# A change to a kernel

A Trainium2 kernel in raw Bass. Each change is traced through the code before it is run; then its result is given, and at the end why.

## The inputs

From the reference program:

~~~python
D_MODEL = 2048
BATCH = 1
SEQ = 256
DEPTH = 1
D_MIX = D_MODEL
D_LRU = D_MIX // 2
D_RWKV = D_MIX - D_LRU
LRU_HEADS = 8
LRU_HEAD_DIM = D_LRU // LRU_HEADS
CONV_WIDTH = 4
LRU_C = 8.0
RWKV_HEAD_DIM = 64
RWKV_HEADS = D_RWKV // RWKV_HEAD_DIM
DECAY_LORA = 64
AAA_LORA = 64
GATE_LORA = 160
RWKV_COLS = 3 * D_RWKV + DECAY_LORA + AAA_LORA + GATE_LORA
IN_COLS = 2 * D_LRU + RWKV_COLS
PEER_HEADS = 8
PEER_NKEYS = 128
PEER_EXPERTS = PEER_NKEYS * PEER_NKEYS
PEER_DQ = 256
PEER_DHALF = PEER_DQ // 2
PEER_TOPK = 16
PEER_BLOCK = 128
NORM_EPS = 1e-6
GN_EPS = 64e-5
kernel_name = "hybrid_rglru_rwkv7_peer"
~~~

The reference program's inputs, by name, type and shape:

~~~text
x: float32 [1, 256, 2048]
norm1_g: float32 [1, 2048]
w_in: float32 [1, 2048, 5408]
conv_w: float32 [1, 4, 1024]
conv_b: float32 [1, 1024]
lru_wa: float32 [1, 8, 128, 128]
lru_ba: float32 [1, 1024]
lru_wi: float32 [1, 8, 128, 128]
lru_bi: float32 [1, 1024]
lru_lambda: float32 [1, 1024]
rwkv_mu: float32 [1, 3360]
rwkv_w0: float32 [1, 1024]
rwkv_w2: float32 [1, 64, 1024]
rwkv_a0: float32 [1, 1024]
rwkv_a2: float32 [1, 64, 1024]
rwkv_g2: float32 [1, 160, 1024]
rwkv_k_k: float32 [1, 1024]
rwkv_k_a: float32 [1, 1024]
rwkv_r_k: float32 [1, 16, 64]
rwkv_lnx_w: float32 [1, 1024]
rwkv_lnx_b: float32 [1, 1024]
w_out: float32 [1, 2048, 2048]
norm2_g: float32 [1, 2048]
peer_wq: float32 [1, 2048, 2048]
peer_keys: float32 [1, 8, 2, 128, 128]
peer_u: float32 [1, 16384, 2048]
peer_v: float32 [1, 16384, 2048]
normf_g: float32 [2048]
~~~

## The kernel

This version passes the check below. Parts that the changes do not touch are left out, as marked.

~~~python
from contextlib import ExitStack
import numpy as np
import concourse.bass as bass
from concourse import mybir
F32 = mybir.dt.float32
F32R = mybir.dt.float32r
U32 = mybir.dt.uint32
BF16 = mybir.dt.bfloat16
ALU = mybir.AluOpType
ACT = mybir.ActivationFunctionType
AX_X = mybir.AxisListType.X
P = 128
SEQ = 256
NT2 = SEQ // P
D = 2048
KC = D // P
PIECE = 1024
# ... lines 18 to 21 left out
CHUNK = 64
# ... lines 23 to 30 left out
COLS = {}
# ... lines 32 to 38 left out
def w_in_order():
    def group(g):
        return [(kind, 2 * g + c) for kind in "rkv" for c in range(2)]
    lru = [(kind, c) for c in range(CT) for kind in ("xb", "gate")]
# ... lines 43 to 46 left out
ORDER = w_in_order()
# ... lines 48 to 55 left out
T_U = T_Q + N_Q
# ... lines 57 to 62 left out
U_FIRST = 65
DD = 1472
DS = D - DD
N_V_COLS = (PIECE, DD - PIECE)
V_CUTS = (0, 512, 1024, DD, D)
TOK4 = 4
LAST_TOKENS = (slice(0, 64), slice(64, SEQ))
N_TOK4 = SEQ // TOK4
S_LAG = 6
BC_TOK = 8
N_BC = SEQ // BC_TOK
N_GATHER = 6
V_RAWS, V_HIS = 4, 3
V_FIRST, V_EVERY = 10, 6
N_ONEJ, N_ONEI, N_ONEG = 4, 10, 4
N_FIRST, N_CAST = 4, 4
PICKS = HEADS * TOPK
SHIFTED = [t for t, (kind, _) in enumerate(ORDER) if kind in ("lora", "r", "k", "v")]
MU = {t: {"r": 0, "k": CT, "v": 2 * CT, "lora": 3 * CT}[ORDER[t][0]] + ORDER[t][1] for t in SHIFTED}
MARKS = [range(9, 18), range(18, 27), range(27, 36), range(36, N_IN)]
RWKV_JOBS = ["zw", "za", "gate", "ss", "kb", "bsum", "vt", "bt", "kt",
             "m1_0", "m1_1", "m0_0", "m0_1", "m3_0", "m3_1", ]
for _lv in range(1, 6):
# ... lines 86 to 109 stand in the diff
    names += [("x2", i, i) for i in range(8)]
    for t in range(N_Q):
        names.append(("tile", T_Q + t, (T_Q + t) % 2))
        names.append(("sub", t, 2 + t % 4))
    for t in range(N_U):
        names.append(("tile", T_U + t, t % NR))
    for i in range(3):
        names.append(("idx", i, NR + i))
    names += [("peer", i, i) for i in range(8)]
    uses, plan = [0] * 8, {}
    for name, i, bank in names:
        plan[name, i] = (bank, uses[bank])
        uses[bank] += 1
    return plan
PLAN = psum_plan()
def full_counts():
    counts, out = [0] * 8, {}
    for (name, i), (bank, _) in PLAN.items():
# ... lines 128 to 132 left out
def hybrid_layer_kernel(nc, a, out):
    ctx = ExitStack()
    with ctx:
        sems = {}
        def sem(name):
            if name not in sems:
                sems[name] = ctx.enter_context(nc.semaphore(name))
            return sems[name]
# ... lines 141 to 143 left out
        def place(name, shape, dt=F32):
            size = 4 * int(np.prod(shape[1:]))
            t = at(name, shape, dt, base[0])
            base[0] += (size + 31) // 32 * 32
            return t
        raw_at = base[0]
        raw = [place(f"raw{i}", [P, PIECE]) for i in range(NR)]
        lo = [at(f"lo{i}", [P, PIECE], F32R, raw_at + 4 * PIECE * i) for i in range(NR)]
        hi = [place(f"hi{i}", [P, PIECE], F32R) for i in range(NR)]
        hT_at = base[0]
        hT = place("hT", [P, 2, KC, SEQ], F32R)
        hT_hi, hT_lo = hT[:, 0], hT[:, 1]
        cols_at = base[0]
        cols = place("cols", [P, NCOL])
        ident = place("ident", [P, P])
        iota = place("iota", [P, P])
        scal = place("scal", [P, 64])
# ... lines 161 to 163 left out
        diag = [at(f"diag{i}", [P, P], F32, idx_at + o) for i, o in enumerate((448, 2080))]
        mshift_at = base[0]
        mshift = [place(f"mshift{i}", [P, 1 + SEQ]) for i in range(2)]
# ... lines 167 to 171 left out
        def ar(name, first, shape, dt=F32):
            assert first + int(np.prod(shape[1:])) * (2 if dt == BF16 else 4) // 4 <= ARENA_F, name
            return at(name, shape, dt, ARENA + 4 * first)
        Zq = ar("Zq", 0, [P, N_QUAD, SEQ, 4])
        f = [0]
        def nx(name, shape, dt=F32):
            t = ar(name, f[0], shape, dt)
            f[0] += int(np.prod(shape[1:]))
            return t
        blk_t = nx("blk", [P, P])
        blk = blk_t[:, :]
        masks = nx("masks", [P, N_MASK - 1, CHUNK])
        mU, m0, m0T = masks[:, 0:2], masks[:, 2], masks[:, 3]
        idc = nx("idc", [P, CHUNK])
        idcb = nx("idcb", [P, CHUNK], BF16)
        d0scan = nx("d0scan", [P, 8 * 65])
        wa2 = nx("wa2", [P, D_LRU])
        g2 = nx("g2", [P, 2, D_LRU])
        wai = nx("wai", [P, 2, CT, P])
        xc = nx("xc", [P, CT, SEQ])
        gate = nx("gate", [P, CT, SEQ])
        yR_hi = nx("yR_hi", [P, CT, SEQ], F32R)
        yR_lo = nx("yR_lo", [P, CT, SEQ], F32R)
        rkv = [nx(f"rkv{i}", [P, 3, 2, SEQ]) for i in range(2)]
        lora = nx("lora", [P, 3, SEQ])
        group_at = f[0]
        w65 = nx("w65", [P, 8, 65])
        aT = nx("aT", [P, 2, SEQ])
        inv_at = f[0]
        iP = nx("iP", [P, 2, SEQ])
        kk = nx("kk", [P, 2, SEQ])
        k2 = nx("k2", [P, 2, SEQ])
        bb = nx("bb", [P, 2, SEQ])
        sq = nx("sq", [P, 2, SEQ])
        gT = nx("gT", [P, 2, SEQ])
        P65 = nx("P65", [P, 8, 65])
        ARt = nx("ARt", [P, 2, 2, SEQ])
        ym_at = f[0]
        bt = nx("bt", [P, 2, SEQ])
        kt = nx("kt", [P, 2, SEQ])
        rk = nx("rk", [P, 2, SEQ])
        bon = nx("bon", [P, 2, SEQ])
        Vt = nx("Vt", [P, 2, NT2, P])
        Bt = nx("Bt", [P, 2, NT2, P])
# ... lines 216 to 222 stand in the diff
        Tm, TT = TmTT[:, 0], TmTT[:, 1]
# ... lines 224 to 230 stand in the diff
        x_sb = ar("x_sb", group_at, [P, NT2, D])
        x_sq = ar("x_sq", group_at + 4096, [P, NT2, D])
        yL_hi = ar("yL_hi", group_at, [P, CT, SEQ], F32R)
        yL_lo = ar("yL_lo", group_at + 2048, [P, CT, SEQ], F32R)
        lr = ar("lr", group_at + 4096, [P, CT, SEQ])
        li = ar("li", group_at + 6144, [P, CT, SEQ])
        la = ar("la", group_at + 8192, [P, CT, SEQ])
        lt = ar("lt", group_at + 10240, [P, CT, SEQ])
        x2 = ar("x2", 0, [P, NT2, D])
        x2_sq = ar("x2_sq", 4096, [P, 8, 512])
        keysT = ar("keysT", 20480, [P, 2 * HEADS, NKEY])
        TK = TOPK_TILE * SEQ
        qT = [ar(f"qT{i}", TK + i * SEQ, [P, SEQ]) for i in range(2)]
        tk_s = ar("tk_s", TK + 512, [P, P])
        tk_cand = ar("tk_cand", TK + 640, [P, TOPK, TOPK])
        tk_cand2 = ar("tk_cand2", TK + 896, [P, TOPK * TOPK])
# ... lines 247 to 266 left out
        oneG = [at(f"oneG{i}", [P, TOK4, P], F32, raw_at + o)
                for i, o in enumerate((51200, 53248, 69632, 71680))]
# ... lines 269 to 286 left out
        sums = ar("sums", 0, [P, NT2, DS])
# ... lines 288 to 291 left out
        ps = ctx.enter_context(nc.psum_tensor("ps", [P, 8, 512], F32))
# ... lines 293 to 322 left out
        def col(name, i=0, n=1):
            first = COLS[name][0] + i
# ... lines 325 to 334 left out
        def bank(name, i):
            return ps[:, PLAN[name, i][0]]
        def freed(name, i):
            return free[PLAN[name, i][0]]
        def wait_full(eng, name, i):
            b, n = PLAN[name, i]
            if name == "tile":
                eng.wait_ge(mm_done, 2 * i + 2)
            else:
                eng.wait_ge(full[b], FULLS[name, i])
# ... lines 345 to 348 left out
        def wait_read(eng, name, i):
            b, n = PLAN[name, i]
            eng.wait_ge(free[b], n + 1)
# ... lines 352 to 358 left out
        def dest(t):
            kind, c = ORDER[t]
# ... lines 361 to 364 left out
        def _(sync):
            xv = a["x"].rearrange("o (t p) d -> p (o t) d", p=P)
            for t in range(NT2):
                for q in range(2):
                    part = slice(PIECE * q, PIECE * q + PIECE)
                    sync.dma_start(x_sb[:, t, part], xv[:, t, part]).then_inc(sem(f"x_in{t}_{q}"), 16)
                if t == 0:
                    sync.dma_start(ident[:, :], a["consts"][:, 0:P]).then_inc(sem("ident_in"), 16)
# ... lines 373 to 434 left out
            for q in range(6):
# ... lines 436 to 440 left out
                first, end = V_CUTS[j], D if j == 3 else V_CUTS[j + 1] + (512 if j == 0 else 0)
                src = sums[:, t] if j == 3 else xg[:, :] if t and j == 0 else xr[:, t, first:end]
                sync.dma_start(outv[:, t, first:end], src).then_inc(sem("out_sent"), 16)
            sync.wait_ge(sem("out_sent"), 96)
        @block.gpsimd
        def _(pool):
# ... lines 447 to 453 left out
            pool.dma_start(blk, a["consts"][:, 2 * P:3 * P]).then_inc(sem("blk_in"), 16)
            for q in range(2):
                rows = slice(CHUNK * q, CHUNK * q + CHUNK)
                pool.dma_start(masks[rows, :, :], a["consts"][rows, 3 * P:m_end].rearrange(
                    "p (m q) -> p m q", q=P)[:, :, rows]).then_inc(sem(f"masks_in{q}"), 16)
# ... lines 459 to 525 left out
            for k in range(NT2 * PICKS):
                gather(k)
                if k >= 128 and k % 8 == 0 and k < 192:
                    q = (k - 128) // 8
                    pool.wait_ge(sem("alo_done"), 6 + q // 2)
                    t, part = q // 4, slice(q % 4 * (DD // 4), (q % 4 + 1) * (DD // 4))
                    pool.dma_start(xr[:, t, part], x2_dram[:, t * D:(t + 1) * D][:, part]).then_inc(
# ... lines 533 to 540 left out
        def _(act):
# ... lines 542 to 544 left out
            def hi_piece(n, it=0, step=2 * NR):
# ... lines 546 to 548 left out
                nc.scalar.activation(hi[n % NR][:, :], raw[n % NR][:, :], ACT.Copy).then_inc(hi_done, 1)
# ... lines 550 to 553 left out
            def squares(x, sq_out, cuts, wait_sum):
                for q, (t, j) in enumerate(SUM_ORDER):
                    wait_sum(q, t, j)
                    first, end = cuts[j], cuts[j + 1]
# ... lines 558 to 581 left out
            def result(t):
                kind, c = ORDER[t]
                wait_full(act, "tile", t)
                pb = bank("tile", t)[:, 0:SEQ]
                if kind == "xb":
                    if c:
                        act.wait_ge(sem("conv_done"), c)
                    nc.scalar.activation(xpad[:, 3:3 + SEQ], pb, ACT.Copy).then_inc(freed("tile", t), 1)
# ... lines 590 to 618 left out
            for g in range(GROUPS):
                marks = list(MARKS[g])
# ... lines 621 to 632 left out
                for c in range(2):
                    ins = nc.scalar.activation(
                        w65[:, 4 * c:4 * c + 4, 1:65],
                        bank("zw", g)[:, c * SEQ:(c + 1) * SEQ].rearrange("p (k t) -> p k t", t=CHUNK),
                        ACT.Tanh, scale=0.5, bias=hw0[:, 2 * g + c:2 * g + c + 1])
                ins.then_inc(freed("zw", g), 1)
# ... lines 639 to 642 left out
                ins.then_inc(freed("za", g), 1)
# ... lines 644 to 650 left out
                nc.scalar.activation(gT[:, :, :].rearrange("p c t -> p (c t)"), bank("gate", g),
                                     ACT.Copy).then_inc(freed("gate", g), 1)
                if 1 in ROOM[g]:
                    his(marks[0])
                act.wait_ge(sem("scan_done"), g + 1)
                nc.scalar.activation(iP[:, :, :].rearrange("p c (k t) -> p (c k) t", t=CHUNK),
                                     P65[:, :, 1:65], ACT.Exp, scale=0.5 * EXPM).then_inc(
                    sem("ip_done"), 1)
                act.wait_ge(sem("ip_done"), g + 1)
                nc.scalar.activation(P65[:, :, :], P65[:, :, :], ACT.Exp, scale=-0.5 * EXPM).then_inc(
                    sem("p_done"), 1)
                if 1 in ROOM[g]:
                    result(marks.pop(0) - 1)
                nc.scalar.activation(scal[:, 63:64], eps_c, ACT.Sqrt)
                wait_full(act, "ss", g)
                nc.scalar.activation(kn[:, :], bank("ss", g)[:, 0:8], ACT.Sqrt).then_inc(
                    freed("ss", g), 1)
                m(2)
                m(3)
                for name, dst in (("vt", Vt), ("bt", Bt), ("kt", Kt)):
                    wait_full(act, name, g)
                    nc.scalar.activation(dst[:, :, :, :].rearrange("p c k t -> p (c k t)"),
                                         bank(name, g), ACT.Copy).then_inc(freed(name, g), 1)
                m(4)
                for lv in range(1, 6):
                    for name, dst in (("t", Tm), ("tt", TT)):
                        for half in range(2):
                            job = f"{name}{lv}_{half}"
                            if (job, g) not in PLAN:
                                continue
                            wait_full(act, job, g)
                            nc.scalar.activation(
                                dst[:, 4 * half:4 * half + 4].rearrange("p a b -> p (a b)"),
# ... lines 684 to 693 stand in the diff
                        nc.scalar.activation(gsd[:, c // 2], gvar[:, c // 2], ACT.Sqrt, scale=1.0 / 64,
                                             bias=gneps_c).then_inc(sem("gsd_done"), 1)
                if g == GROUPS - 1:
                    result(N_IN - 1)
                act.wait_ge(sem("y_f32"), g + 1)
                nc.scalar.activation(yR_hi[:, 2 * g:2 * g + 2, :], yT[:, :, :], ACT.Copy).then_inc(
                    sem("yR_hi"), 1)
                assert not marks
            def hi_out(first, last):
                for n in range(first, last + 1):
                    hi_piece(2 * T_OUT + n)
            hi_out(2, 3)
            act.wait_ge(sem("yR_lo"), GROUPS)
            for c in range(CT):
                wait_full(act, "lru", c)
                nc.scalar.activation(lr[:, c], bank("lru", c)[:, 0:SEQ], ACT.Tanh, scale=0.5,
                                     bias=hba[:, c:c + 1])
                nc.scalar.activation(li[:, c], bank("lru", c)[:, SEQ:2 * SEQ], ACT.Tanh, scale=0.5,
                                     bias=hbi[:, c:c + 1]).then_inc(freed("lru", c), 1)
# ... lines 713 to 723 left out
            for h in range(2):
                act.wait_ge(sem("om_done"), h + 1)
                mine = lru_part(lt, h)
                nc.scalar.activation(mine, mine, ACT.Sqrt).then_inc(sem("om_root"), 1)
            hi_out(8, 11)
            for h in range(2):
                act.wait_ge(sem("yL_f32"), h + 1)
                nc.scalar.activation(lru_part(yL_hi, h), lru_part(lt, h), ACT.Copy).then_inc(
# ... lines 732 to 745 left out
            def scores_out(t):
                wait_full(act, "sub", t)
                nc.scalar.activation(sub[:, :, t, :], bank("sub", t)[:, 0:2 * P].rearrange(
                    "p (a b) -> p a b", a=2), ACT.Copy).then_inc(freed("sub", t), 1)
            for t in range(N_Q):
# ... lines 751 to 755 left out
                nc.scalar.activation(qT[t % 2][:, :], bank("tile", T_Q + t)[:, 0:SEQ], ACT.Copy).then_inc(
# ... lines 757 to 760 left out
            def scores_in(i, part=slice(0, SEQ)):
                wait_full(act, "tile", T_U + i)
                nc.scalar.activation(Zq[:, i // 4, part, i % 4], bank("tile", T_U + i)[:, part],
                                     ACT.Copy).then_inc(sem("z_in"), 1)
            for i in range(N_U):
# ... lines 766 to 782 left out
                if i == U_FIRST:
                    for q in range(3):
                        wait_full(act, "idx", q)
                        nc.scalar.activation(idxT[:, q], bank("idx", q)[:, 0:SEQ], ACT.Copy).then_inc(
                            freed("idx", q), 1)
            def v_hi(k):
# ... lines 789 to 792 left out
                nc.scalar.activation(vhi[i % V_HIS][:, cols_v], vraw[i % V_RAWS][:, cols_v],
                                     ACT.Copy).then_inc(hi_done, 1)
# ... lines 795 to 807 left out
            def gates_in(g):
                act.wait_ge(sem("gates_made"), g + 1)
                nc.scalar.activation(
                    Zq[:, :, TOK4 * g:TOK4 * g + TOK4, :].rearrange(
                        "p q t k -> p q (t k)").rearrange("p q (k t) -> p q k t", k=4),
                    gate_bank(g).rearrange("p (t q k) -> p q k t", t=TOK4, k=4), ACT.Copy).then_inc(
                    sem("gates_placed"), 1)
            def weights_turned(t):
                act.wait_ge(sem("wT_out"), t + 1)
                nc.scalar.activation(wT[:, t], sum_bank(t)[:, 0:P], ACT.Copy).then_inc(
# ... lines 818 to 840 left out
            def act_hi(q, part=slice(0, 4)):
                if q >= 2:
                    act.wait_ge(mm_done, 2 * T_V + 8 * (q - 1))
                nc.scalar.activation(
                    a_hi[q % 2][:, part, :].rearrange("p k (g t) -> p k g t", t=TOK4),
                    Zq[:, q].rearrange("p t k -> p (t k)").rearrange(
                        "p (g k t) -> p k g t", k=4, t=TOK4)[:, part], ACT.Copy).then_inc(
# ... lines 848 to 855 left out
            for k in range(2 * V_HIS, 2 * N_V):
                v_hi(k)
                done = k - 2 * V_HIS
# ... lines 859 to 878 left out
            for j in range(2):
                part = slice(512 * j, 512 * j + 512)
# ... lines 881 to 883 left out
        def _(dve):
            chain = [0]
            V = nc.vector
            def link(ins):
                chain[0] += 1
                ins.then_inc(sem("dve_chain"), 1)
                dve.wait_ge(sem("dve_chain"), chain[0])
# ... lines 891 to 893 left out
            def out_of(ins, name, i):
                ins.then_inc(freed(name, i), 1)
                wait_read(dve, name, i)
# ... lines 897 to 900 left out
            def ts(o, i, s1, s2, op0, op1=None):
                return V.tensor_scalar(o, i, s1, s2, op0, op1) if op1 is not None else \
                    V.tensor_scalar(o, i, s1, None, op0)
            def stt(o, i0, s, i1, op0, op1):
                return V.scalar_tensor_tensor(out=o, in0=i0, scalar=s, in1=i1, op0=op0, op1=op1)
            def diagonals(i):
                dve.wait_ge(sem("sd_done"), i)
                link(V.reciprocal(rs, sd))
                for t in range(NT2):
                    ts(diag[t][:, :], ident[:, :], rs[:, t:t + 1], None, ALU.mult).then_inc(
                        sem("diag_done"), 1)
            def sum_squares(i):
                dve.wait_ge(sem("squares_done"), 8 * i)
                V.tensor_reduce(ssq, ssq8.rearrange("p (t j) -> p t j", t=NT2), AX_X,
                                ALU.add).then_inc(sem("ssq_done"), 1)
            def turned_lo(job, gain):
                for j in range(8):
# ... lines 918 to 922 left out
                    ins.then_inc(freed(job, j), 1)
# ... lines 924 to 928 left out
            for t in range(NT2):
                dve.wait_ge(sem(f"x_in{t}_0"), 16)
# ... lines 931 to 934 left out
                V.tensor_tensor(ssq[:, t:t + 1], ssq8[:, 2 * t:2 * t + 1], ssq8[:, 2 * t + 1:2 * t + 2],
                                ALU.add).then_inc(sem("row_sum"), 1)
# ... lines 937 to 940 left out
                ts(diag[t][:, :], ident[:, :], rs[:, t:t + 1], None, ALU.mult).then_inc(
# ... lines 942 to 952 left out
            for q in range(2):
                rows = slice(CHUNK * q, CHUNK * q + CHUNK)
# ... lines 955 to 957 left out
            def result(t):
                kind, c = ORDER[t]
# ... lines 960 to 1000 left out
            def unit_rows(g, t):
                yd = y_tm[:, t].rearrange("p c (h i) -> p (c h) i", h=2)
# ... lines 1003 to 1010 left out
            for g in range(GROUPS):
                marks = list(MARKS[g])
# ... lines 1013 to 1043 left out
                out_of(ins, "kb", g)
                link(stt(bb[:, :, :], aT[:, :, :], 1.0, kk[:, :, :], ALU.add, ALU.mult))
                mark(V.tensor_tensor(bt[:, :, :], bb[:, :, :], iP[:, :, :], ALU.mult), "bk_done", g + 1)
                dve.wait_ge(sem("p_done"), g + 1)
                link(stt(ARt[:, 0].rearrange("p c (k t) -> p (c k) t", t=CHUNK),
                         kk[:, :, :].rearrange("p c (k t) -> p (c k) t", t=CHUNK), -2.0,
                         P65[:, :, 0:64], ALU.mult, ALU.mult))
                mark(V.tensor_tensor(ARt[:, 1].rearrange("p c (k t) -> p (c k) t", t=CHUNK),
                                     R.rearrange("p c (k t) -> p (c k) t", t=CHUNK),
                                     P65[:, :, 1:65], ALU.mult), "ar_done", g + 1)
                m(3)
                wait_full(dve, "bsum", g)
                out_of(V.tensor_tensor(bon[:, :, :].rearrange("p c t -> p (c t)"), bank("bsum", g),
                                       Vv.rearrange("p c t -> p (c t)"), ALU.mult), "bsum", g)
                def mask_b(mask, n):
                    return mask.unsqueeze(1).broadcast_to([P, n, CHUNK])
                def masked(job, dst):
                    return V.tensor_tensor(
                        dst, bank(job, g).rearrange("p (n w q) -> p n w q", n=4, w=2),
                        mU.unsqueeze(1).broadcast_to([P, 4, 2, CHUNK]), ALU.mult)
                for par in range(2):
                    mine = slice(4 * par, 4 * par + 4)
                    wait_full(dve, f"m1_{par}", g)
                    out_of(masked(f"m1_{par}", L1[:, mine]), f"m1_{par}", g)
                    wait_full(dve, f"m0_{par}", g)
                    out_of(V.tensor_tensor(
                        TT[:, mine, :], bank(f"m0_{par}", g)[:, 0:4 * CHUNK].rearrange(
                            "p (n q) -> p n q", n=4), mask_b(m0T, 4), ALU.mult), f"m0_{par}", g)
                    wait_full(dve, f"m3_{par}", g)
                    out_of(V.tensor_tensor(
                        Tm[:, mine, :], bank(f"m3_{par}", g)[:, 0:4 * CHUNK].rearrange(
                            "p (n q) -> p n q", n=4), mask_b(m0, 4), ALU.mult), f"m3_{par}", g)
                    both = TmTT[:, :, mine, :]
                    mark(V.tensor_tensor(both, both, idc[:, :].unsqueeze(1).unsqueeze(1).broadcast_to(
                        [P, 2, 4, CHUNK]), ALU.add), "first_inverse", 2 * g + par + 1)
                mid = marks.pop(0)
                for lv in range(1, 6):
                    for half in range(2):
                        job = f"y{lv}_{half}"
                        wait_full(dve, job, g)
                        out_of(V.tensor_tensor(Ym[:, 4 * half:4 * half + 4],
                                               bank(job, g)[:, 0:4 * CHUNK].rearrange(
                                                   "p (a q) -> p a q", a=4),
                                               mask_b(masks[:, 3 + lv], 4), ALU.mult), job, g)
                    if lv == 1:
                        for par in range(2):
                            wait_full(dve, f"m2_{par}", g)
                            out_of(masked(f"m2_{par}", L2[:, 4 * par:4 * par + 4]), f"m2_{par}", g)
                    elif lv < 4:
                        lo_piece(2 * mid + lv)
                    elif lv == 4:
# ... lines 1095 to 1122 stand in the diff
                    if c < 3:
                        m(6 + c)
                    if c == 2:
                        unit_rows(g, 0)
                los(marks[0])
                unit_rows(g, 1)
                dve.sem_inc(sem("y_rows_done"), 1)
                result(marks.pop(0) - 1)
                wait_full(dve, "yt", g)
                for c in range(2):
                    ins = ts(yT[:, c], bank("yt", g)[:, c * SEQ:(c + 1) * SEQ], cg("lnw", c),
                             cg("lnb", c), ALU.mult, ALU.add)
                out_of(ins, "yt", g)
                link(V.tensor_tensor(yT[:, :, :], yT[:, :, :], bon[:, :, :], ALU.add))
                mark(V.tensor_tensor(yT[:, :, :], yT[:, :, :], gT[:, :, :], ALU.mult), "y_f32", g + 1)
                dve.wait_ge(sem("yR_hi"), g + 1)
                mark(V.tensor_tensor(yR_lo[:, 2 * g:2 * g + 2, :], yT[:, :, :],
# ... lines 1140 to 1142 left out
            def lo_out(first, last):
                for n in range(first, last + 1):
                    lo_piece(2 * T_OUT + n)
            lo_out(2, 3)
            for h in range(2):
                wait_read(dve, "lru", LRU_HALF[h][-1])
                link(stt(lru_part(li, h), lru_part(li, h), 1.0, lru_part(xc, h), ALU.add, ALU.mult))
            lo_out(4, 5)
            for h in range(2):
                dve.wait_ge(sem("la_lt_done"), h + 1)
                link(V.tensor_tensor(lru_part(lr, h), lru_part(la, h), lru_part(la, h), ALU.mult))
                mark(stt(lru_part(lt, h), lru_part(lr, h), 1.0, lru_part(lt, h), ALU.add, ALU.mult),
# ... lines 1155 to 1158 left out
            for h in range(2):
                dve.wait_ge(sem("om_root"), h + 1)
                link(stt(lru_part(li, h), lru_part(li, h), 0.5, lru_part(lt, h), ALU.mult, ALU.mult))
                lo_out(8 + 2 * h, 8 + 2 * h)
                for c in LRU_HALF[h]:
                    link(V.tensor_tensor_scan(lr[:, c], la[:, c], li[:, c], 0.0, ALU.mult, ALU.add))
# ... lines 1165 to 1175 left out
            def add_rows(t, chunks):
                dve.wait_ge(mm_done, 2 * T_Q) if t else dve.wait_ge(sem("rows_out"), 1)
                for j in chunks:
                    xs = x2[:, t, j * 512:(j + 1) * 512]
                    V.tensor_tensor(xs, xs, bank("out", 4 * t + j), ALU.add).then_inc(
                        freed("out", 4 * t + j), 1)
            def norm_rows(t):
                dve.wait_ge(sem("squares_done"), 4 * t + 4)
                V.tensor_reduce(ssq[:, t:t + 1], ssq8[:, 4 * t:4 * t + 4], AX_X, ALU.add).then_inc(
# ... lines 1185 to 1187 left out
                ts(diag[t][:, :], ident[:, :], rs[:, t:t + 1], None, ALU.mult).then_inc(
# ... lines 1189 to 1194 left out
            def z_add(i, part=slice(0, SEQ), n=0):
                dve.wait_ge(sem("z_in"), i + n + 1)
                lo_part = slice(SEQ + part.start, SEQ + part.stop)
                V.tensor_tensor(Zq[:, i // 4, part, i % 4], bank("tile", T_U + i)[:, lo_part],
                                Zq[:, i // 4, part, i % 4], ALU.add).then_inc(freed("tile", T_U + i), 1)
# ... lines 1200 to 1246 left out
            steps.append(lambda: dve.sem_inc(sem("best_sub"), 1))
# ... lines 1248 to 1280 left out
            last = 2 * (T_U + U_FIRST) + 2
# ... lines 1282 to 1295 left out
            def one_hots(g):
                tok = slice(TOK4 * g, TOK4 * g + TOK4)
                for made, out_name, q, n in ((madeJ, "oneJ", 1, 3), (madeI, "oneI", 0, 2)):
                    if g >= n:
                        dve.wait_ge(sem(f"{out_name}_out{g % n}"), 16 * (g // n))
                    V.tensor_tensor(
                        made[g % n][:, :, :], idxT[:, q, tok].unsqueeze(2).broadcast_to([P, TOK4, P]),
                        iota[:, :].unsqueeze(1).broadcast_to([P, TOK4, P]), ALU.is_equal).then_inc(
# ... lines 1304 to 1323 left out
            def one_hot_jt(g):
# ... lines 1325 to 1331 left out
                ts(one_jt(g)[:, :, :], cast_tokens(g), p_number, None, ALU.is_equal).then_inc(
# ... lines 1333 to 1339 left out
            def summed(g):
                dve.wait_ge(sem("picks_chosen"), g + 1)
                V.tensor_reduce(wgt[:, TOK4 * g:TOK4 * g + TOK4],
                                pick_bank(g).rearrange("p (t i) -> p t i", t=TOK4), AX_X,
                                ALU.add).then_inc(sem("picks_summed"), 1)
# ... lines 1345 to 1348 left out
            for s in range(N_TOK4 + S_LAG):
# ... lines 1350 to 1353 left out
                if s % 2 == 0 and 4 <= s <= N_TOK4 + 2:
                    b = (s - 4) // 2
                    dve.wait_ge(sem("gelu_done"), b + 1)
                    part = slice(8 * b, 8 * b + 8)
                    V.tensor_tensor(wgt[:, part], wgt[:, part], idxT[:, 2, part], ALU.mult).then_inc(
# ... lines 1359 to 1387 left out
            for k in range(2 * V_HIS, 2 * N_V):
                v_lo(k)
                done = k - 2 * V_HIS
# ... lines 1391 to 1397 left out
            def add_dense(t, j):
                dve.wait_ge(mm_done, 2 * (T_V + N_V) - 1 + t)
                xs = xr[:, t, V_CUTS[j]:V_CUTS[j + 1]]
                V.tensor_tensor(xs, xs, ps[:, 3 * t + j, 0:V_CUTS[j + 1] - V_CUTS[j]], ALU.add).then_inc(
                    sem("xr_done"), 1)
            def row_sum(t):
                dve.wait_ge(sem("squares_done"), 8 + (5 if t == 0 else 8))
                V.tensor_reduce(ssq[:, t:t + 1], ssq8[:, 4 * t:4 * t + 4], AX_X, ALU.add).then_inc(
# ... lines 1406 to 1409 left out
            def scaled_out(t, xs, part):
                stt(xs, xs, rs[:, t:t + 1], gf[:, part], ALU.mult, ALU.mult).then_inc(
# ... lines 1412 to 1422 left out
            for j in range(2):
                part = slice(512 * j, 512 * j + 512)
                V.tensor_tensor(xg[:, part], xr[:, 1, part], gf[:, part], ALU.mult).then_inc(
# ... lines 1426 to 1433 left out
        def _(pe):
            def mm(o, lhsT, rhs, start, stop):
                return nc.tensor.matmul(o, lhsT, rhs, start=start, stop=stop, skip_group_check=True)
# ... lines 1437 to 1447 left out
            def tile_part(t, half, first, last):
                n = 2 * t + half
                if half == 0 and first == 0:
                    wait_free(pe, "tile", t)
                if first == 0:
                    pe.wait_ge(lo_done, n + 1)
                o = bank("tile", t)[:, 0:SEQ]
                for k in range(first, last):
                    kc = 8 * half + k
                    wh, wl = (w[n % NR][:, k * P:(k + 1) * P] for w in (hi, lo))
                    mm(o, wh, hT_hi[:, kc], kc == 0, False)
                    mm(o, wh, hT_lo[:, kc], False, False)
                    ins = mm(o, wl, hT_hi[:, kc], False, kc == 15)
                if last == 8:
                    ins.then_inc(mm_done, 1)
# ... lines 1463 to 1517 left out
            for g in range(GROUPS):
                marks = list(MARKS[g])
# ... lines 1520 to 1524 left out
                def job(name):
                    wait_free(pe, name, g)
                    return bank(name, g)
                def done(ins, name):
                    ins.then_inc(full[PLAN[name, g][0]], 1)
# ... lines 1530 to 1578 left out
                def half_rows(q):
                    return slice(CHUNK * q, CHUNK * q + CHUNK)
                def scores(kind, width, lhs, rhs, turned=False):
                    outs = [job(f"{kind}_{par}") for par in range(2)]
                    for c in range(2):
                        for t in range(NT2):
                            for q in range(2):
                                tok = slice(t * P + CHUNK * q, t * P + CHUNK * q + CHUNK)
                                at_n = width * CHUNK * (2 * c + t)
                                first, last = c == 0 and t == 0, c == 1 and t == 1
# ... lines 1589 to 1596 left out
                    for par in range(2):
                        done(ins[par], f"{kind}_{par}")
                scores("m1", 2, lambda hp, c, tok: bt[hp, c, tok], lambda hp, c, tok: ARt[hp, :, c, tok])
                scores("m0", 1, lambda hp, c, tok: bt[hp, c, tok], lambda hp, c, tok: ARt[hp, 0, c, tok],
                       turned=True)
                scores("m3", 1, lambda hp, c, tok: ARt[hp, 0, c, tok], lambda hp, c, tok: bt[hp, c, tok])
                mid = marks.pop(0)
                tile_part(mid, 0, 0, 8)
                def block(o, half, n, q_in, q_out, lhs, rhs, first):
                    rows = half_rows(q_in)
                    return mm(o[half_rows(q_out), CHUNK * n:CHUNK * n + CHUNK], lhs(rows, 4 * half + n),
                              rhs(rows, 4 * half + n), first and n == 0, n == 3)
                for lv in range(1, 6):
                    for half in range(2):
                        if lv == 1:
                            pe.wait_ge(sem("first_inverse"), 2 * g + half + 1)
                        o = job(f"y{lv}_{half}")
                        if lv > 1:
                            wait_read(pe, f"t{lv - 1}_{half}", g)
                        for q in range(2):
                            rows = half_rows(q)
                            mm(o[half_rows(1 - q), 0:4 * CHUNK].rearrange("p (a q) -> p a q", a=4),
                               identb[rows, rows],
                               idcb[rows, :].unsqueeze(1).broadcast_to([CHUNK, 4, CHUNK]), True, False)
                        for n in range(4):
                            for q in range(2):
                                ins = block(o, half, n, q, 1 - q, lambda rows, k: L1[rows, k, 0],
                                            lambda rows, k: Tm[rows, k], False)
                        done(ins, f"y{lv}_{half}")
                    if lv == 1:
                        scores("m2", 2, lambda hp, c, tok: kt[hp, c, tok], lambda hp, c, tok: ARt[hp, :, c, tok])
                    if lv < 5:
                        tile_part(mid, 1, 2 * lv - 2, 2 * lv - 1)
                    for half in range(2):
                        wait_read(pe, f"y{lv}_{half}", g)
                        if lv > 1:
                            wait_read(pe, f"tt{lv - 1}_{half}", g)
                        ot = job(f"t{lv}_{half}") if lv < 5 else None
                        ott = job(f"tt{lv}_{half}")
                        for n in range(4):
                            for q in range(2):
                                if lv < 5:
                                    it = block(ot, half, n, q, 1 - q, lambda rows, k: TT[rows, k],
                                               lambda rows, k: Ym[rows, k], True)
                                itt = block(ott, half, n, q, q, lambda rows, k: Ym[rows, k],
                                            lambda rows, k: TT[rows, k], True)
                        if lv < 5:
                            done(it, f"t{lv}_{half}")
                        done(itt, f"tt{lv}_{half}")
                    if lv < 5:
                        tile_part(mid, 1, 2 * lv - 1, 2 * lv)
                for name in ("vt", "bt", "kt", "m2_0", "m2_1"):
# ... lines 1649 to 1718 stand in the diff
                        tile_part(marks[0], 1, 0, 8)
                o = job("yt")
                pe.wait_ge(sem("y_rows_done"), g + 1)
                for c in range(2):
                    for t in range(NT2):
                        q = 2 * c + t
                        ins = nc.tensor.transpose(o[:, q * P:(q + 1) * P], y_tm[:, t, c], ident[:, :])
                done(ins, "yt")
            pe.wait_ge(sem("wai_in"), 32)
            pe.wait_ge(sem("conv_done"), CT)
            def lru_gates(c):
                wait_free(pe, "lru", c)
                for q in range(2):
                    ins = mm(bank("lru", c)[:, q * SEQ:(q + 1) * SEQ], wai[:, q, c], xc[:, c],
                             q == 0, q == 1)
                ins.then_inc(full[PLAN["lru", c][0]], 1)
# ... lines 1735 to 1759 left out
            for t in range(NT2):
                ah, al = (x[:, CT - 1, t * P:(t + 1) * P] for x in (yL_hi, yL_lo))
                for half in range(2):
                    n = n_last + half
                    for w, lhsT, e in ((hi[n % NR], ah, False), (lo[n % NR], ah, False),
                                       (hi[n % NR], al, True)):
                        for j in range(2):
                            ins = mm(bank("out", 4 * t + 2 * half + j), lhsT,
# ... lines 1768 to 1822 left out
            def weights_out(t):
                pe.wait_ge(sem("w_done"), 16 * t + 16)
                nc.tensor.transpose(sum_bank(t)[:, 0:P], wgt[:, t * P:(t + 1) * P],
                                    ident[:, :]).then_inc(sem("wT_out"), 1)
# ... lines 1827 to 1840 left out
            def dense(i, t, chunks):
                ah, al = (x[(i // 4) % 2][:, i % 4, t * P:(t + 1) * P] for x in (a_hi, a_lo))
                for w, lhsT, s, e in ((vhi[i % V_HIS], ah, i == 0, False),
                                      (vlo[i % V_RAWS], ah, False, False),
                                      (vhi[i % V_HIS], al, False, i == N_V - 1)):
                    for j in chunks:
                        first, end = V_CUTS[j], V_CUTS[j + 1]
# ... lines 1848 to 1859 left out
def _consts():
    t, s = np.arange(P)[:, None], np.arange(P)[None, :]
    eye = np.eye(P)
    same = (t // CHUNK) == (s // CHUNK)
    def pairs(lv):
        return ((t >> (lv + 1)) == (s >> (lv + 1))) & ((t >> lv) % 2 == 1) & ((s >> lv) % 2 == 0)
    blk = ((t // 64) == (s // 64)).astype(np.float32)
# ... lines 1867 to 1882 left out
def kernel(**inputs):
# ... lines 1884 to 1890 left out
    for t, (kind, c) in enumerate(ORDER):
        first = starts[kind] + c * P
        part = w_in[:, first:first + P]
# ... lines 1894 to 1911 left out
    for name, arr in arrays.items():
        arr = np.ascontiguousarray(arr)
        fed[f"in_{name}"] = arr
        aps[name] = nc.dram_tensor(f"in_{name}", arr.shape, _mybir.dt.from_np(arr.dtype),
                                   kind="ExternalInput").ap()
# ... lines 1917 to 1920 left out
~~~

## The check

Each version is built for the chip and then run in the instruction-level simulator with its race detector on. The run must end, and the outputs must be finite and agree with the reference within bounds. A version can fail by a data race, a semaphore race, a deadlock, NaN or inf, wrong values, a read of memory that it has not written, or a refusal by the build. The simulator fills memory that was never written with NaN and refuses most reads of bytes that still belong to an earlier tile.

## Change 1, to the kernel above

~~~diff
--- before.py
+++ after.py
@@ -86,24 +86,22 @@
     RWKV_JOBS += [f"y{_lv}_0", f"y{_lv}_1"] + (["m2_0", "m2_1"] if _lv == 1 else [])
     for _half in range(2):
         RWKV_JOBS += [f"{_kind}{_lv}_{_half}" for _kind in (("t", "tt") if _lv < 5 else ("tt",))]
-RWKV_JOBS += ["r0", "yc0", "st0", "sa0", "r1", "st1", "sa1", "r2", "yc1", "st2", "sa2", "r3", "sa3"]
-RWKV_JOBS += ["yt"]
+CHUNK_BANKS = {"r0": 5, "r1": 6, "yc0": 7, "yc1": 2, "st": 3, "sa": 4}
+RWKV_CHUNKS = [("r0", 0), ("r1", 0), ("yc0", 0), ("yc1", 0), ("st", 0), ("sa", 0), ("r0", 1), ("r1", 1),
+               ("st", 1), ("sa", 1), ("r0", 2), ("r1", 2), ("yc0", 1), ("yc1", 1), ("st", 2), ("sa", 2),
+               ("r0", 3), ("r1", 3), ("sa", 3)]
 def psum_plan():
     names = [("x1", i, i % 8) for i in range(8)]
-    ring = 0
     for t in range(9):
         names.append(("tile", t, t % 2))
     for g in range(GROUPS):
         for t in MARKS[g]:
             names.append(("tile", t, t % 2))
-        for job in RWKV_JOBS:
-            if job in ("r1", "r3"):
-                names.append((job, g, shared))
-                continue
-            if job in ("r0", "r2"):
-                shared = 2 + ring % 6
-            names.append((job, g, 2 + ring % 6))
-            ring += 1
+        for n, job in enumerate(RWKV_JOBS):
+            names.append((job, g, 2 + n % 6))
+        for kind, c in RWKV_CHUNKS:
+            names.append((f"{kind}_{c}", g, CHUNK_BANKS[kind]))
+        names.append(("yt", g, 5))
     for c in range(CT):
         names.append(("lru", c, (2, 3, 6, 7)[c % 4]))
     names += [("out", i, i) for i in range(8)]
@@ -216,7 +214,7 @@
         Kt = nx("Kt", [P, 2, NT2, P])
         L1 = nx("L1", [P, 8, 2, CHUNK])
         L2 = nx("L2", [P, 8, 2, CHUNK])
-        ST1 = nx("ST1", [P, 2, P])
+        ST1 = nx("ST1", [P, 2, 64])
         kn = nx("kn", [P, 8])
         gsum, gvar, gsd = (nx(name, [P, NT2, 4]) for name in ("gsum", "gvar", "gsd"))
         TmTT = ar("TmTT", inv_at, [P, 2, 8, CHUNK])
@@ -224,7 +222,7 @@
         Ym = ar("Ym", ym_at, [P, 8, CHUNK])
         Rm = ar("Rm", group_at, [P, 4, 64])
         SA = ar("SA", group_at + 256, [P, NT2, 4, 64])
-        ST = [ar("ST0", group_at + 768, [P, 2, P]), ST1]
+        ST = [ar("ST0", group_at + 768, [P, 2, 64]), ST1]
         y_tm = ar("y_tm", inv_at, [P, NT2, 2, P])
         yT = ar("yT", inv_at + 512, [P, 2, SEQ])
         ysq = ar("ysq", ym_at, [P, 4, 64])
@@ -684,10 +682,10 @@
                                 bank(job, g)[:, 0:4 * CHUNK], ACT.Copy).then_inc(freed(job, g), 1)
                 for c in range(4):
                     rows = slice(64 * (1 - c % 2), 64 * (1 - c % 2) + 64)
-                    wait_full(act, f"r{c}", g)
-                    nc.scalar.activation(Rm[rows, :, :].rearrange("p a b -> p (a b)"),
-                                         bank(f"r{c}", g)[rows, 0:256], ACT.Copy).then_inc(
-                        freed(f"r{c}", g), 1)
+                    for par in range(2):
+                        wait_full(act, f"r{par}_{c}", g)
+                        nc.scalar.activation(Rm[rows, par:4:2, :], bank(f"r{par}_{c}", g)[rows, 0:P].rearrange(
+                            "p (a b) -> p a b", a=2), ACT.Copy).then_inc(freed(f"r{par}_{c}", g), 1)
                     m(6 + c)
                     if c % 2:
                         act.wait_ge(sem("gvar_done"), 2 * g + c // 2 + 1)
@@ -1095,28 +1093,29 @@
                         result(mid - 1)
                 for c in range(4):
                     rows = slice(64 * (c % 2), 64 * (c % 2) + 64)
+                    wait_full(dve, f"sa_{c}", g)
+                    out_of(V.tensor_copy(SA[rows, c // 2].rearrange("p a b -> p (a b)"),
+                                         bank(f"sa_{c}", g)[rows, 0:256]), f"sa_{c}", g)
                     if c < 3:
-                        pcm = sq[:, c % 2].rearrange("p (c q) -> p c q", c=2)
-                        for ct in range(2):
-                            k = 4 * ct + c
-                            link(ts(pcm[:, ct], blk, P65[:, k, 64:65], None, ALU.mult))
-                    wait_full(dve, f"sa{c}", g)
-                    out_of(V.tensor_copy(SA[rows, c // 2].rearrange("p a b -> p (a b)"),
-                                         bank(f"sa{c}", g)[rows, 0:256]), f"sa{c}", g)
-                    if c < 3:
-                        wait_full(dve, f"st{c}", g)
+                        wait_full(dve, f"st_{c}", g)
+                        decay = P65[:, :, 64:65].rearrange("p (a k) o -> p a (k o)", a=2)[:, :, c:c + 1]
                         out_of(V.tensor_tensor(ST[(c + 1) % 2][:, :, :],
-                                               bank(f"st{c}", g)[:, 0:256].rearrange(
-                                                   "p (c q) -> p c q", c=2), pcm, ALU.mult),
-                               f"st{c}", g)
+                                               bank(f"st_{c}", g)[:, 0:P].rearrange(
+                                                   "p (c q) -> p c q", c=2),
+                                               decay.broadcast_to([P, 2, 64]), ALU.mult),
+                               f"st_{c}", g)
                     if c % 2:
                         t = c // 2
-                        wait_full(dve, f"yc{t}", g)
-                        yp = bank(f"yc{t}", g)[:, 0:256].rearrange("p (h i) -> p h i", h=4)
                         yd = y_tm[:, t].rearrange("p c (h i) -> p (c h) i", h=2)
-                        link(V.tensor_reduce(gsum[:, t], yp, AX_X, ALU.add))
-                        out_of(stt(yd, gsum[:, t].unsqueeze(2).broadcast_to([P, 4, 64]), -1.0 / 64, yp,
-                                   ALU.mult, ALU.add), f"yc{t}", g)
+                        yp = [bank(f"yc{par}_{t}", g)[:, 0:P].rearrange("p (h i) -> p h i", h=2)
+                              for par in range(2)]
+                        for par in range(2):
+                            wait_full(dve, f"yc{par}_{t}", g)
+                            ins = V.tensor_reduce(gsum[:, t, par:4:2], yp[par], AX_X, ALU.add)
+                        link(ins)
+                        for par in range(2):
+                            out_of(stt(yd[:, par:4:2], gsum[:, t, par:4:2].unsqueeze(2).broadcast_to(
+                                [P, 2, 64]), -1.0 / 64, yp[par], ALU.mult, ALU.add), f"yc{par}_{t}", g)
                         link(V.tensor_tensor(ysq[:, :, :], yd, yd, ALU.mult))
                         mark(V.tensor_reduce(gvar[:, t], ysq[:, :, :], AX_X, ALU.add),
                              "gvar_done", 2 * g + t + 1)
@@ -1649,70 +1648,86 @@
                     wait_read(pe, name, g)
                 def head(hl):
                     return 4 * (hl % 2) + 2 * (hl // 2)
-                def by_blocks(o, lhs, rhs, first, last):
+                def place(hl):
+                    return slice(CHUNK * (hl // 2), CHUNK * (hl // 2) + CHUNK)
+                def values(part, t, hl):
+                    return Vt[part, hl // 2, t, 64 * (hl % 2):64 * (hl % 2) + 64]
+                def from_values(t):
+                    outs = [job(f"{kind}{par}_{n}") for kind, n in (("r", 2 * t), ("yc", t)) for par in range(2)]
                     for hl in range(4):
                         for q in range(2):
-                            rows = half_rows(q)
-                            ins = mm(o[rows, CHUNK * hl:CHUNK * hl + CHUNK], lhs(rows, head(hl)),
-                                     rhs(rows, hl), first and hl == 0, last and hl == 3)
-                    return ins
+                            part, par = half_rows(q), hl % 2
+                            ins = mm(outs[par][half_rows(1 - q), place(hl)], L2[part, head(hl) + t, 0],
+                                     values(part, t, hl), hl < 2, False)
+                            last = mm(outs[2 + par][part, place(hl)], L2[part, head(hl) + t, 1],
+                                      values(part, t, hl), hl < 2, False)
+                            if t == 0 and hl >= 2 and q == 1:
+                                done(ins, f"r{par}_0")
+                    last.then_inc(sem("values_out"), 1)
+                    return outs[2:]
+                oy = from_values(0)
                 for c in range(4):
                     rows, t = half_rows(c % 2), c // 2
                     turned = half_rows(1 - c % 2)
                     tok = slice(64 * c, 64 * c + 64)
-                    def values(part, hl):
-                        return Vt[part, hl // 2, t, 64 * (hl % 2):64 * (hl % 2) + 64]
-                    o = job(f"r{c}")
-                    if c % 2 == 0:
-                        oy = job(f"yc{t}")
+                    if c:
+                        o = [job(f"r{par}_{c}") if c != 2 else bank(f"r{par}_{c}", g) for par in range(2)]
+                        wait_read(pe, f"st_{c - 1}", g)
+                        pe.wait_ge(sem("values_out"), 2 * g + t + 1)
                         for hl in range(4):
-                            for q in range(2):
-                                part, place = half_rows(q), slice(CHUNK * hl, CHUNK * hl + CHUNK)
-                                ins = mm(o[half_rows(1 - q), place], L2[part, head(hl) + t, 0],
-                                         values(part, hl), hl == 0, False)
-                                mm(oy[part, place], L2[part, head(hl) + t, 1], values(part, hl),
-                                   hl == 0, False)
-                    if c:
-                        wait_read(pe, f"st{c - 1}", g)
+                            ct, par = hl // 2, hl % 2
+                            mine = half_rows(par)
+                            ins = mm(o[par][turned, place(hl)], ARt[mine, 0, ct, tok], ST[c % 2][mine, ct],
+                                     False, hl >= 2)
+                            mm(oy[par][rows, place(hl)], ARt[mine, 1, ct, tok], ST[c % 2][mine, ct],
+                               False, False)
+                            if ct:
+                                done(ins, f"r{par}_{c}")
+                    if c < 3:
+                        o = job(f"st_{c}")
                         for ct in range(2):
-                            ins = mm(o[turned, ct * P:(ct + 1) * P], ARt[:, 0, ct, tok],
-                                     ST[c % 2][:, ct], False, c % 2 == 1)
-                    done(ins, f"r{c}")
-                    if c:
-                        for ct in range(2):
-                            mm(oy[rows, ct * P:(ct + 1) * P], ARt[:, 1, ct, tok], ST[c % 2][:, ct],
+                            for par in range(2):
+                                mm(o[half_rows(par), CHUNK * ct:CHUNK * ct + CHUNK],
+                                   Kt[rows, ct, t, CHUNK * par:CHUNK * par + CHUNK],
+                                   Vt[rows, ct, t, CHUNK * par:CHUNK * par + CHUNK], ct == 0, False)
+                        if c:
+                            mm(o[:, 0:P], ident[:, :], ST[c % 2][:, :, :].rearrange("p c q -> p (c q)"),
                                False, False)
-                    if c < 3:
-                        o = job(f"st{c}")
-                        for ct in range(2):
-                            mm(o[:, ct * P:(ct + 1) * P], Kt[rows, ct, t], Vt[rows, ct, t], ct == 0, False)
-                        if c:
-                            mm(o[:, 0:256], ident[:, :], ST[c % 2][:, :, :].rearrange("p c q -> p (c q)"),
-                               False, False)
-                    osa = job(f"sa{c}")
+                    osa = job(f"sa_{c}")
                     if c == 0:
                         for half in range(2):
                             wait_read(pe, f"tt5_{half}", g)
-                    wait_read(pe, f"r{c}", g)
-                    for hl in range(4):
-                        ins = mm(osa[rows, 64 * hl:64 * hl + 64], TT[turned, head(hl) + t], Rm[turned, hl],
-                                 hl == 0, hl == 3)
-                    done(ins, f"sa{c}")
+                    for par in range(2):
+                        wait_read(pe, f"r{par}_{c}", g)
+                        for hl in (par, 2 + par):
+                            ins = mm(osa[rows, 64 * hl:64 * hl + 64], TT[turned, head(hl) + t],
+                                     Rm[turned, hl], hl == 0, hl == 3)
+                    done(ins, f"sa_{c}")
                     if c < 3:
                         m(6 + c, (0,))
                     else:
                         tile_part(marks[0], 0, 0, 2)
-                    wait_read(pe, f"sa{c}", g)
+                    wait_read(pe, f"sa_{c}", g)
                     if c < 3:
                         for ct in range(2):
-                            ins = mm(o[:, ct * P:(ct + 1) * P], Bt[rows, ct, t],
-                                     SA[rows, t, 2 * ct:2 * ct + 2].rearrange("p a b -> p (a b)"),
-                                     False, ct == 1)
-                        done(ins, f"st{c}")
+                            for par in range(2):
+                                ins = mm(o[half_rows(par), CHUNK * ct:CHUNK * ct + CHUNK],
+                                         Bt[rows, ct, t, CHUNK * par:CHUNK * par + CHUNK],
+                                         SA[rows, t, 2 * ct + par], False, ct == 1)
+                        done(ins, f"st_{c}")
                     if c % 2:
-                        done(by_blocks(oy, lambda part, n: L1[part, n + t, 1],
-                                       lambda part, hl: SA[part, t, hl], False, True), f"yc{t}")
-                    if c < 3:
+                        for hl in range(4):
+                            for q in range(2):
+                                part = half_rows(q)
+                                ins = mm(oy[hl % 2][part, place(hl)], L1[part, head(hl) + t, 1],
+                                         SA[part, t, hl], False, hl >= 2)
+                            if hl >= 2:
+                                done(ins, f"yc{hl % 2}_{t}")
+                    if c == 1:
+                        tile_part(marks[0], 1, 0, 4)
+                        oy = from_values(1)
+                        tile_part(marks.pop(0), 1, 4, 8)
+                    elif c < 3:
                         m(6 + c, (1,))
                     else:
                         tile_part(marks[0], 0, 2, 8)
~~~

### Trace

1. Hunks, in order.
 - Plan: the rotating r/yc/st/sa jobs become fixed: r0→5, r1→6, yc0→7, yc1→2, st→3, sa→4, yt→5. The other jobs take `2 + n % 6`, restarting each group.
 - `ST0`/`ST1` shrink from [P,2,128] to [P,2,64], and later arena offsets move.
 - ACT: one r copy becomes two into `Rm[rows, par:4:2]`.
 - DVE: the block mask `pcm` is gone. The state is scaled by `decay`, and yc is reduced from two banks.
 - PE: `from_values(t)` issues the value products early. There are 64-row state matmuls, a `values_out` semaphore, and `tile_part` calls replacing `m(7, (1,))`.

2. Plan order against issue order. `RWKV_JOBS` holds 15 base names, 8 at level 1, 18 at levels 2 to 4 and 4 at level 5, 45 in all.
 - The last are t4_1 (39, bank 5), tt4_1 (40, bank 6), y5_0 (bank 7), y5_1 (bank 2), tt5_0 (bank 3), tt5_1 (bank 4).
 - So r0_0 follows t4_1, r1_0 follows tt4_1, yc0_0 follows y5_0, yc1_0 follows y5_1, st_0 follows tt5_0 and sa_0 follows tt5_1. All six are already issued, with readers that do not depend on the chunk phase.
 - Next group: zw on 2 follows yc1_1, za on 3 follows st_2, gate on 4 follows sa_3, ss on 5 follows yt, kb on 6 follows r1_3, bsum on 7 follows yc0_1. Each has a reader in group g.
 - Per-bank issue order in PE matches the plan.

3. Does every planned job get one `full` increment?
 - r{par}_0: `if t == 0 and hl >= 2 and q == 1`, once per par.
 - r{par}_1 to _3: `if ct: done(...)`, once per par.
 - yc: `if hl >= 2`, once per par and t.
 - st_0 to st_2, sa_0 to sa_3 and yt: once each.
 - r{par}_2 calls `job` in `from_values(1)` and `bank` at c=2, so it has one wait and one increment. The body of `full_counts` is left out; one per non-tile job is what `wait_full` needs.

4. Is chunk 1's value product lost between r0_0 and r0_1?
 - `from_values(0)` with q=0 writes half 1 of bank 5 (chunk 0's turned half). q=1 writes half 0, chunk 1's turned half.
 - r0_1 is again bank 5 and adds with start False. ACT reads only rows 64:128 for r0_0.
 - Start True is on hl=0 (par 0) and hl=1 (par 1) for both q, clearing each half once. hl=2,3 land in clear columns and overwrite. The Trainium skill's PSUM page gives the clear as bank × written quadrants, so the q=1 start leaves q=0's half alone.
 - At c=1 the bits of half 0 are set and the state product adds. The fixed banks keep this intact.

5. Two PE row tiles in one bank × quadrant?
 - `from_values`: row tile q writes r half 1-q and yc half q, disjoint quadrants. The PSUM page measures the collision at bank × quadrant. The tiling guide it quotes speaks more broadly of one bank, so some doubt remains; `block` for y jobs has the same shape.
 - State product: row tile `par` writes `o[par][turned]`. At c=1, par=0, that half was last written by row tile 1, a real hazard. `pe.wait_ge(sem("values_out"), 2 * g + t + 1)` waits for `last`, and matmuls complete in program order. Values are g=0: 1 at c=1, 2 at c=2,3; g=3: 7, then 8. Two increments per group agree.
 - L1 product: row tile 1 writes yc0 half 1 after row tile 0 wrote it. Between them stands `wait_read(pe, f"sa_{c}", g)`. The sa matmuls were issued after the state ones and complete later, so this is ordered.
 - `from_values(1)` rewrites bank 5 half 0 from row tile 1 after r0_1 came from row tile 0; `job("r0_2")` waits for ACT's read, which follows completion.
 - st: Kt and Bt use one row tile `rows` into both halves. The identity matmul spans all rows, overlapping that row tile, so the two do not run side by side.

6. Are ACT and PE in one bank together? r0_c is signalled at hl=2, and only hl=3 follows, into bank 6 (and 2). For yc0, hl=3 goes to bank 2. DVE reads each only after its own `wait_full`. No overlap appears.

7. State arithmetic. `o[half_rows(par), 64*ct]` gets Kt.T @ Vt of head 2ct+par, the diagonal block formerly kept by `blk`.
 - ARt[mine, :, ct, tok] contracts with ST[mine, ct], both on partitions 64*par, output [64,64] at place(hl)=64*ct. It matches ACT's split `par:4:2`: a=0→hl par, a=1→hl 2+par.
 - Identity: ST flattened is 128 columns onto 0:P. Start is ct==0 for each par, so both halves are cleared before it.
 - decay: [P,8,1] → [P,2,4] → column c → P65[:,4ct+c,64], the old k. Merging (k o) joins stride 65 with a size-1 dim; whether the builder's `rearrange` accepts that is not printed, a small doubt. One PSUM input with one SBUF input is legal for VectorE.

8. ST hazards. DVE at c writes ST[(c+1)%2] after st_c full, when PE's chunk c-1 reads of that buffer are complete. c=0 writes ST1, c=1 reads it and writes ST0, c=2 reads ST0. Nothing is read unwritten. ST0 ends at group_at+896, inside its old room.

9. yc on DVE. Two reduces write gsum par 0,2 and 1,3; only the second is linked. VectorE is strict FIFO, so waiting for the second's completion covers the first. Each stt writes `yd[:, par:4:2]` with yp h=hl//2; head numbering agrees. `ysq` is read after both `out_of` waits.

10. Deadlock at c=1? PE signals st_1, yc0_0 and yc1_0, then waits in `job("yc0_1")` for DVE's yc0_0 read. DVE has sa_1, st_1 and yc0_0 available before its `m(7)`. ACT's gsd step needs gvar, which follows. `tile_part(marks[0], 1, 0, 4)` needs lo_done for half 1, as the old half-1 call would. Nothing circular.

11. Is `m(7, (1,))` conditional? Groups 0 to 2 have 9 marks and group 3 has `range(36, N_IN)`, 43-36=7 by 16 lru, 24 rkv and 3 lora tiles. `ROOM[g]` lets slots be absent. If slot 7 were absent in group 3, the unconditional pop would use up the last tile. `ROOM` and `m` are left out; slot 1 is printed as conditional, slot 7 undetermined. Ranges 0:4 and 4:8 otherwise cover half 1 of the tile and increment mm_done once.

12. Names and removals. `by_blocks` is replaced and L1's index head(hl)+t is unchanged. The local `place` shadows the allocator only inside `_(pe)`. Rm at c=2 is rewritten after r0_2 full, later than sa_0's completion. sa's order 0,2,1,3 keeps start on hl 0.

13. Weighing. No printed line yields a fault. The riskiest new access is the row-tile-par accumulation into quadrants just written by the other row tile, closed by the `values_out` wait. Remaining doubts are `ROOM` in group 3, the unit-dim `rearrange` and the simulator's breadth on row tiles. The forecast is a pass.

Verdict before the run: it passes the check (chance of passing: 82 in 100).

### Result

The version passed the check. It also gave the right result on a Trainium2 chip.

## Why change 1 passed

A near version failed with a data race:

~~~text
PsumBankConflict: PSUM bank conflict (core 0): PE WRITE(ps) and the earlier PE WRITE(ps) both use PSUM bank 6, partitions 64-95, and nothing orders them: the earlier instruction is PE instruction #1195 and engine PE is only synchronized with PE instructions through #1170. PSUM collision: two Tensor Engine matmuls from different row tiles (stationary operands at SBUF partitions 0 and 64, tiling mode 64x64) write the same PSUM bank quadrant (partitions 64-127 and 64-127) without ordering. The PE array runs different row tiles of one tiling mode concurrently; on trn2 this is NRT error 1004 (PSUM_COLLISION) at 4 or more fp32 columns per matmul and silently wrong sums at 1-2 columns.
[cut]
~~~

From that version to this one:

~~~diff
--- before.py
+++ after.py
@@ -1660,8 +1660,9 @@
                             ins = mm(outs[par][half_rows(1 - q), place(hl)], L2[part, head(hl) + t, 0],
                                      values(part, t, hl), hl < 2, False)
-                            mm(outs[2 + par][part, place(hl)], L2[part, head(hl) + t, 1],
-                               values(part, t, hl), hl < 2, False)
+                            last = mm(outs[2 + par][part, place(hl)], L2[part, head(hl) + t, 1],
+                                      values(part, t, hl), hl < 2, False)
                             if t == 0 and hl >= 2 and q == 1:
                                 done(ins, f"r{par}_0")
+                    last.then_inc(sem("values_out"), 1)
                     return outs[2:]
                 oy = from_values(0)
@@ -1673,4 +1674,5 @@
                         o = [job(f"r{par}_{c}") if c != 2 else bank(f"r{par}_{c}", g) for par in range(2)]
                         wait_read(pe, f"st_{c - 1}", g)
+                        pe.wait_ge(sem("values_out"), 2 * g + t + 1)
                         for hl in range(4):
                             ct, par = hl // 2, hl % 2
~~~

The riskiest place is chunk 2 of a group. `from_values(1)` is issued at the end of c=1, after `done(ins, f"st_{c}")` for st_1. `wait_read(pe, f"st_{c - 1}", g)` at c=2 therefore says nothing about its matmuls.

In it, q=0 reads SBUF half 0 and writes half 1 of the r banks. At c=2 `turned` is also half 1, and hl=1 reads `ARt[mine, 0, ct, tok]` at partition 64 and writes r1, `"r1": 6`. These are two row tiles in one bank quadrant. At hl=0, bank 5 gets row tile 0 both times and cannot clash. yc1 in bank 2, half 0, has the same crossing as r1.

The near version's message names bank 6, partitions 64-127, and row tiles 0 and 64. That fits hl=1 at c=2: of the accumulations that the added wait precedes, only those of c=2 cross row tiles in bank 6. The differing lines are `last.then_inc(sem("values_out"), 1)` and `pe.wait_ge(sem("values_out"), 2 * g + t + 1)`. Matmuls complete in program order (a TensorE skill-page rule), so `last` covers the whole block. That different row tiles of one tiling mode must be ordered where they write the same PSUM bank quadrant comes from the message and the PSUM page.

The trace in hindsight. The forecast was right. Step 5 decided it: it found the row-tile crossing and the `values_out` wait.

Step 5 is false in "At c=1, par=0, that half was last written by row tile 1, a real hazard". st_0 is signalled after `from_values(0)`, so `wait_read(pe, f"st_{c - 1}", g)` already orders c=1. c=3 is likewise covered by st_2. The exposed chunk is c=2, par 1, in banks 6 and 2.

Step 6 is false in "only hl=3 follows": the hl=2 write to `oy[par]`, bank 7, also comes after the signalled matmul. It is still not bank 5.

The pass settles the doubts on `ROOM` and `m` (left out) and on the unit-dimension `rearrange`. The identity matmul's exclusion in step 5 rested on a guess.

To carry over. When matmuls are issued ahead of the chunk that accumulates onto them, check for each chunk whether the semaphore it waits on was signalled after those early matmuls, wherever a different row tile writes the same PSUM bank and quadrant.
